# Two-layer trunk mixing retention and biased attention with gated per-layer embeddings

A Trainium2 kernel in Tile, and a series of changes to it. Each change is traced through the code, then its result is given.

The kernel runs two layers over 256 rows of width 1024, each projecting eight weight blocks, mixing them by attention and by retention, and adding gated results into `x_t`. Weights reach SBUF in a lane order made by `laned`, are split into rounded parts `hi` and `lo`, and are multiplied as three matmuls whose moving operand `columns` reads back in natural column order. A build-time model, `Flow`, keeps a clock per engine and slot counts per tag; generator chains name an engine, a cost and the slots they need, and `pick` chooses the earliest step, the lowest key first among those ready, for `lay` to lay. The order in which steps are laid is the order in which instructions are issued, and the framework derives the semaphores from the tiles each instruction reads and writes. The first query weights come in eight blocks, block 0 in two column halves loaded by `first_block(0)` and `late_columns`, and `first_rows` consumes them.

## The inputs

The reference program's inputs, by name, type and shape:

~~~text
x: float32 [1, 256, 1024]
p: float32 [2, 1, 256, 256]
norm_g: float32 [2, 1024]
w_in: float32 [2, 1024, 4096]
ret_norm_g: float32 [2, 512]
q_norm_g: float32 [2, 128]
k_norm_g: float32 [2, 128]
rel_bias: float32 [32, 4]
w_out: float32 [2, 1024, 1024]
w_ple: float32 [2, 256, 1024]
ple_norm_g: float32 [2, 1024]
w_ple_gate: float32 [2, 1024, 1024]
~~~

## The kernel

This version passes the check below. Parts that the changes do not touch are left out, as marked.

~~~python
import collections
import math
from contextlib import ExitStack
import numpy as np
import concourse.bass as bass
import concourse.tile as tile
from concourse import mybir
from concourse._compat import with_exitstack
F32 = mybir.dt.float32
F32R = mybir.dt.float32r
U16 = mybir.dt.uint16
AF = mybir.ActivationFunctionType
ALU = mybir.AluOpType
AX = mybir.AxisListType
P = 128
D = 1024
S = 256
MT = S // P
KT = D // P
DEPTH = 2
H = 4
DH = 128
GW = 512
PLE = 256
N_BUCKETS = 32
MAX_DISTANCE = 2048
ROPE_THETA = 10000.0
EPS = 1e-6
NEG_INF = -1e30
RQ, RK, RV, RZ, MQ, MK, MV, MZ = range(8)
ORDER = (MQ, MK, RQ, RK, MZ, MV, RV, RZ)
WARM = 9
SPAN = 384
C_ROT = 0
C_DEC = MT * 2 * DH
C_END = C_DEC + H * 256
BLOCK = GW + S
Q_NG = 0
Q_RG = Q_NG + DEPTH * KT
Q_QG = Q_RG + DEPTH * H
Q_KG = Q_QG + DEPTH
Q_END = Q_KG + DEPTH
FIRST = 2 * S + Q_END
EARLY = {0: FIRST, "late": S, ("K", 0): GW, 1: BLOCK, ("K", 1): GW, **{k: BLOCK for k in range(2, KT)}}
PE, ACT, DVE, POOL, SP = range(5)
ROW = 0.227
LANES, LINE = 4, 4
TILE = 12 * ROW
HOP = 0.15
TURN = 0
AHEAD = 1.6
U_BUFS, W_BUFS, T_BUFS = 3, 2, 3
BUFS = dict(T=T_BUFS, V=1, G=1, PS=1)
S_BUFS, H_BUFS = 8, 5
LIFT = {("gen", 38): 4.0, ("rope", 3): -7.0, ("gen", 4): -4.0, ("gate", 1): 1.0, ("hr1", 3): 2.0}
class Chain:
    count = collections.Counter()
    def __init__(self, gen, key, at):
        self.gen, self.key, self.ready, self.done, self.on = gen, key, at, False, None
        self.name = gen.__name__, Chain.count[gen.__name__]
        Chain.count[gen.__name__] += 1
        self.next()
    def due(self):
        return (self.key() if callable(self.key) else self.key) + LIFT.get(self.name, 0.0)
    def next(self):
        try:
            self.want = next(self.gen)
        except StopIteration:
            self.want, self.done = None, True
class Mark:
    done, ready = False, 0.0
class Flow:
    def __init__(self, slots):
        self.clock = {PE: 0.0, ACT: 3.0, DVE: 1.0, POOL: 1.0, SP: 0.7}
        self.dma = 0.0
        self.live = []
        self.free_at = {k: [0.0] * n for k, n in slots.items()}
        self.lent, self.lending = [], False
        self.loaded, self.after_turn = 0.0, False
        self.end = 0.0
    def begin(self, gen, key, at=None):
        c = Chain(gen, key, self.clock[PE] + HOP if at is None else at)
        if not c.done:
            self.live.append(c)
        return c
    def reach(self, mark):
        mark.done, mark.ready = True, self.end
    def soon(self, slack):
        return self.clock[PE] + slack
    def can(self, c):
        eng, cost, take, after, mb = c.want
        r = c.ready if c.on in (None, eng) else c.ready + HOP
        for w in after:
            if not w.done:
                return None
            r = max(r, w.ready + HOP)
        for s in take:
            if not self.free_at[s]:
                return None
            r = max(r, min(self.free_at[s]))
        if mb is None:
            return r
        r = max(r, self.dma - self.backlog())
        if mb and callable(c.key) and r < c.due():
            for o in self.live:
                if o.want[0] == SP and o.want[4] == TURN:
                    t = self.can(o)
                    if t is not None and t < r + AHEAD:
                        r = max(r, t + 1.3)
        return r
    def backlog(self):
        return 9.0 if self.dma < 14 else 1.6 if self.dma < 60 else 0.7
    def pick(self):
# ... lines 114 to 118 left out
        best = None
        for eng, cs in by.items():
            start = max(self.clock[eng], min(r for r, _ in cs))
            if best is None or start < best[0]:
                best = start, eng, cs
        if best is None:
            return None
        start, eng, cs = best
        return start, min((c for r, c in cs if r <= start), key=Chain.due)
    def lay(self, start, c):
        eng, cost, take, after, mb = c.want
        for s in take:
            t = min(self.free_at[s])
            self.free_at[s].remove(t)
            self.got = None
            for i, (at, names) in enumerate(self.lent):
                if s == "w" and at == t:
                    self.got = self.lent.pop(i)[1]
                    break
        if eng == POOL and start - self.clock[POOL] > 1.5:
            cost += 0.9
        self.end = self.clock[eng] = start + cost
        c.ready, c.on = self.end, eng
        if mb is not None:
            rate = 3.3 if self.dma < 11 else 2.5
            if mb and self.after_turn:
                self.dma += 0.1
            self.after_turn = not mb
            self.dma = max(self.dma, start + (1.3 if mb else 1.0)) + (rate * mb if mb else 1.4)
            c.ready = self.dma + (0.9 if mb else 0.65)
            if mb:
                self.loaded = start
            else:
                c.ready += 0.75 * max(0.0, self.loaded + 2.6 - start)
        c.next()
        if c.done:
            self.live.remove(c)
    def free(self, name, at=None):
        self.free_at[name].append(self.end if at is None else at)
    def lend(self, *names):
        t = self.end + 1e-6 * len(self.lent)
        for n in names:
            t = max(t, min(self.free_at[n]))
            self.free_at[n].remove(min(self.free_at[n]))
        self.back(names, t)
    def back(self, names, at):
        if names is None:
            self.free("w", at)
        elif self.lending:
            at += 1e-7
            self.free("w", at)
            self.lent.append((at, names))
        else:
            for n in names:
                self.free(n, at)
    def run(self):
        while (p := self.pick()) is not None and p[0] <= self.clock[PE]:
            self.lay(*p)
    def row(self, us):
        self.run()
        self.clock[PE] += us
    def force(self):
        p = self.pick()
        assert p is not None, [c.want for c in self.live]
        self.lay(*p)
    def need(self, c):
        while not c.done:
            self.force()
        self.clock[PE] = max(self.clock[PE], c.ready + HOP)
    def take(self, name):
        while not self.free_at[name]:
            self.force()
        t = min(self.free_at[name])
        self.free_at[name].remove(t)
        self.clock[PE] = max(self.clock[PE], t)
    def drain(self):
        while self.live:
            self.force()
def ask(eng, cost, take=(), after=(), mb=None):
    return eng, cost, take, after, mb
@with_exitstack
def tile_hybrid_trunk(ctx: ExitStack, tc: tile.TileContext, early, x, pT, ple_g, rel_bias,
                      w_in, w_out, w_ple, w_gate, consts, out):
    nc = tc.nc
    E_ = mybir.EngineType
    ctx.enter_context(tc.manual_schedule(engines={E_.PE, E_.SP, E_.Activation, E_.DVE, E_.Pool}))
    def pool(name, bufs, space=None):
        kw = {} if space is None else {"space": space}
        return ctx.enter_context(tc.tile_pool(name=name, bufs=bufs, **kw))
    Chain.count.clear()
    flow = Flow(dict(wst=S_BUFS, w=H_BUFS, tmp=4, tok=3, u16=U_BUFS, w16=W_BUFS, T=T_BUFS, PS=1, V=1, G=1, K2=1, Q2=1, acc=4, mix=4))
    cp = pool("cp", 1)
    cq = pool("cq", 1)
    wst_p = pool("wst", S_BUFS)
    wh_p = pool("wh", H_BUFS)
    wl_p = pool("wl", H_BUFS)
    cr = pool("cr", 1)
    act_p = pool("act", 2)
    cs = pool("cs", 1)
    xp = pool("xp", 1)
    big = pool("big", T_BUFS)
    tmp_p = pool("tmp", 4)
    tok_p = pool("tok", 3)
    sm = pool("sm", 4)
    acc_p = pool("acc", 4, bass.MemoryType.PSUM)
    mix_p = pool("mix", 4, bass.MemoryType.PSUM)
    dram = pool("dram", 1, bass.MemoryType.DRAM)
    def small(n, name):
        return sm.tile([P, n], F32, name=name)
    par = cp.tile([P, Q_END], F32, name="par")
    warm = small(1, "warm")
    nc.vector.memset(warm, 0.0)
    nc.scalar.activation(warm, warm, AF.Tanh)
    ones = nc.const_aps.tensor(1.0, (P, GW), mybir.dt.bfloat16)
    ps0 = mix_p.tile([P, GW], F32, name="mix")
    for i in range(WARM):
        nc.tensor.matmul(ps0, ones[:, :P], ones, start=True, stop=True)
    flow.clock[PE] = 4.3
    x_t = xp.tile([P, MT, D], F32, name="x_t")
    cst = cp.tile([P, C_END], F32, name="cst")
    neghalf = cq.tile([P, 8], F32, name="neghalf")
    nc.vector.memset(neghalf, -0.5)
    rb = cr.tile([H, N_BUCKETS], F32, name="rb")
    cq.tile([P, 16], F32, name="gap")
    cs.tile([P, 32], F32, name="gap")
    nc.scalar.dma_start(rb, rel_bias)
    qkg = cq.tile([P, DEPTH], F32, name="qkg")
    rot = cst[:, C_ROT:C_DEC].rearrange("p (m t d) -> p m t d", m=MT, t=2)
    dec = cst[:, C_DEC:C_END].rearrange("p (h n) -> p h n", h=H)
    tbias = cp.tile([P, H, S], F32, name="tb")
    def load(dst, src, mb, after=()):
        def gen():
            yield ask(SP, 0.45, after=after, mb=mb)
            nc.sync.dma_start(dst(), src())
            yield ask(SP, 0.0)
        return gen()
    class Stage:
        all, skip = [], 0
        def __init__(self, src):
            self.names = [None, None]
            self.i = len(Stage.all)
            Stage.all.append(self)
            self.parts = [None, None]
            self.chains = [None, None]
            self.src = src
            self.lead = [9.3] * 2
            if src is not None:
                for c in range(self.skip, 2):
                    self.chains[c] = flow.begin(self.gen(c), lambda c=c: due(2 * self.i + c) - self.lead[c], 0.0)
        def gen(self, c):
            yield ask(SP, 0.42, take=("wst",), mb=0.5)
            s = wst_p.tile([P, 2, GW], F32, name="wst")
# ... lines 271 to 274 left out
            if names == ("K2",):
                both = big.tile([P, 2, 2, GW], F32R, name="K2", bufs=1)
                hi, lo = both[:, 0], both[:, 1]
            else:
                hi, lo = (big.tile([P, 2, GW], F32R, name=n, bufs=BUFS[n]) for n in names) if names else (
                    wh_p.tile([P, 2, GW], F32R, name="wh"), wl_p.tile([P, 2, GW], F32R, name="wl"))
# ... lines 281 to 286 left out
        def part(self, c):
            now[0] = max(now[0], 2 * self.i + c)
            flow.need(self.chains[c])
            return self.parts[c]
        def free(self, c):
            flow.back(self.names[c], flow.clock[PE])
    now = [0]
    def due(i):
        return flow.clock[PE] + (i - now[0]) * TILE
    class Parts:
        def __init__(self):
            self.both = act_p.tile([P, KT, 2, S], F32R, name="a")
            self.hi, self.lo = self.both[:, :, 0], self.both[:, :, 1]
            self.made = {}
        def of(self, m, k):
            return (v[:, k, m * P:(m + 1) * P] for v in (self.hi, self.lo))
        def need(self, m, k):
            if (m, k) in self.made:
                flow.need(self.made.pop((m, k)))
    def columns(w, sl):
        t0, t1 = sl.start // P, sl.stop // P
        return bass.AP(tensor=w.tensor, offset=w.offset + (LANES - 1 - t0) * LINE,
                       ap=[w.ap[0], [-LINE, t1 - t0], [LANES * LINE, P // LINE], [1, LINE]])
    def lanes(w):
        return columns(w, slice(0, GW))
    def mm3(ps, a, m, k, stage, kk, start, stop, cols=slice(0, GW)):
        a.need(m, k)
        wh, wl = stage.part(kk // 2)[kk % 2]
        ah, al = a.of(m, k)
        flow.row(3 * ROW * (1.0 if cols.stop - cols.start == GW else 0.53))
        wh, wl = columns(wh, cols), columns(wl, cols)
        nc.tensor.matmul(ps, ah, wh, start=start, stop=False)
        nc.tensor.matmul(ps, ah, wl, start=False, stop=False)
        nc.tensor.matmul(ps, al, wh, start=False, stop=stop)
    def bank(pool, name):
        flow.take(name)
        return pool.tile([P, GW], F32, name=name)
    groups = []
    def tick():
        while groups:
            conds, fn, banks, margin = groups[0]
            cs = [c for f in conds for c in f()]
            if any(c is None for c in cs) or not all(c.done and c.ready + margin <= flow.clock[PE] for c in cs):
                return
            if sum(t + (0 if conds else margin) <= flow.clock[PE] for t in flow.free_at["mix"]) < banks:
                return
            groups.pop(0)
            fn()
    def force_groups():
        while groups:
            conds, fn, *_ = groups.pop(0)
            for f in conds:
                for c in f():
                    flow.need(c)
            fn()
    a0 = Parts()
    gains = {}
    def early_block(key):
        at = sum(EARLY[k] for k in list(EARLY)[:list(EARLY).index(key)])
        return early[:, at:at + EARLY[key]]
    def first_block(k, home, at):
        b = home[:, at:at + BLOCK]
        w = b[:, :GW] if k else home[:, at:at + 2 * FIRST].rearrange("p (t n) -> p t n", t=2)[:, :, :S].rearrange("p t (l n) -> p t l n", n=2 * LINE)
        src = b[:, GW:] if k else home[:, at + S:at + 2 * S]
        n = BLOCK if k else FIRST
        yield ask(SP, 0.43, mb=n / 2048)
        nc.sync.dma_start(home[:, at:at + n], early_block(k))
        yield ask(ACT, 0.62 if k else 0.36, take=() if k % 2 else ("w",))
        if k == 0:
            gains["g"] = home[:, at + 2 * S:at + FIRST]
            nc.gpsimd.tensor_copy(par, gains["g"])
        if k % 2 == 0:
            firsts["w"] = wh_p.tile([P, 2, GW], F32R, name="wh"), wl_p.tile([P, 2, GW], F32R, name="wl")
        hi, lo = firsts[k, "w"] = [v[:, k % 2] for v in firsts["w"]]
        if k:
            nc.scalar.copy(hi, w)
            firsts[k, "lo"] = flow.begin(first_low(k, w, hi, lo), k - 19.7, flow.end + HOP)
        else:
            firsts["split"] = [v.rearrange("p (l t n) -> p t l n", t=2, n=2 * LINE) for v in (hi, lo)]
            nc.scalar.copy(firsts["split"][0][:, 0], w[:, 0])
        g = gains["g"][:, Q_NG + k:Q_NG + k + 1]
        if k < 3:
            yield ask(DVE, 0.35)
            nc.vector.tensor_scalar(a0.hi[:, k], src, g, None, op0=ALU.mult)
        else:
            yield ask(ACT, 0.45)
            nc.scalar.activation(a0.hi[:, k], src, AF.Copy, scale=g)
        firsts[k, "a"] = flow.begin(first_input(k, src, g), k - (19.6 if k else 19.9), flow.end)
    def late_columns(home):
        w = home[:, :2 * FIRST].rearrange("p (t n) -> p t n", t=2)[:, :, :S]
        yield ask(SP, 0.43, mb=S / 2048)
        nc.sync.dma_start(w[:, 1], early_block("late"))
        w = w.rearrange("p t (l n) -> p t l n", n=2 * LINE)
        yield ask(ACT, 0.36)
        hi, lo = firsts["split"]
        nc.scalar.copy(hi[:, 1], w[:, 1])
        firsts[0, "lo"] = flow.begin(first_low(0, w, hi, lo), -19.7, flow.end + HOP)
    def key_block(k):
        yield ask(SP, 0.43, take=() if k else ("wst",), mb=0.25)
        if not k:
            firsts["K"] = wst_p.tile([P, 2, GW], F32, name="wst")
        src = firsts["K"][:, k]
        nc.sync.dma_start(src, early_block(("K", k)))
        yield ask(ACT, 0.62 if k else 0.36, take=() if k else ("w",))
        if not k:
            firsts["Kw"] = wh_p.tile([P, 2, GW], F32R, name="wh"), wl_p.tile([P, 2, GW], F32R, name="wl")
# ... lines 393 to 396 left out
        else:
            firsts["K", k, "half"] = flow.begin(key_half(src, hi, lo), -19.65, flow.end - 0.36)
            nc.scalar.copy(hi[:, :S], src[:, :S])
    def key_half(src, hi, lo):
        yield ask(DVE, 0.35)
        nc.vector.tensor_copy(hi[:, S:], src[:, S:])
        firsts["K", 0, "lo"] = flow.begin(key_low(0, src, hi, lo), -19.6, flow.end + HOP)
    def key_low(k, src, hi, lo):
        yield ask(DVE, 0.605)
        nc.vector.tensor_tensor(lo, src, hi.bitcast(F32), op=ALU.subtract)
        if k:
            flow.free("wst")
    def first_done(k):
        firsts["left", k] = firsts.get(("left", k), 2) - 1
        if k >= 4 and not firsts["left", k]:
            flow.free("wst")
    def first_low(k, w, hi, lo):
        yield ask(DVE, 0.605)
        nc.vector.tensor_tensor(lo, w, hi.bitcast(F32), op=ALU.subtract)
        first_done(k)
    def first_input(k, src, g):
        yield ask(DVE, 0.4)
        nc.vector.scalar_tensor_tensor(a0.lo[:, k], src, g, a0.hi[:, k].bitcast(F32),
                                       op0=ALU.mult, op1=ALU.subtract)
        first_done(k)
    firsts = {}
    class FirstStage(Stage):
        def __init__(self, src, skip):
            self.skip = skip
            super().__init__(src)
    def first_rows(k, ps, start, stop, key=()):
        now[0] = max(now[0], k // 2 + (k > 1))
        flow.need(firsts[key + (k,)])
        wh, wl = firsts[key + (k, "w")]
        if key + (k, "half") in firsts:
            flow.need(firsts[key + (k, "half")])
        rows = [(("lo", "hi"), wh, (k, "a")), (("hi", "lo"), wl, key + (k, "lo"))]
        order = [(("hi", "hi"), wh, None)] + (rows if k == 0 or key else rows[::-1])
        for i, (which, w, c) in enumerate(order):
            if c:
                flow.need(firsts[c])
            halves = k + i == 0 and not key
            for j, sl in enumerate([slice(S, GW), slice(0, S)] if halves else [slice(0, GW)]):
                if j:
                    flow.need(firsts["late"])
                for m in range(MT):
                    flow.row(0.12 if halves else ROW)
                    nc.tensor.matmul(ps[m][:, sl], (a0.lo if which[0] == "lo" else a0.hi)[:, k, m * P:(m + 1) * P],
                                     columns(w, sl), start=start and i + j == 0, stop=stop and i == 2)
    def first_blocks():
        home, at = act_p.tile([P, KT, 2, S], F32, name="a").rearrange("p k t s -> p (k t s)"), 0
        for k in range(KT):
            if k >= 4:
                flow.take("wst")
                home, at = wst_p.tile([P, 2, GW], F32, name="wst").rearrange("p k n -> p (k n)"), 0
            firsts[k,] = flow.begin(first_block(k, home, at), k - 20.0, 0.0)
            if k == 0:
                firsts["late"] = flow.begin(late_columns(home), -19.95, 0.0)
            if k < 2:
                firsts["K", k] = flow.begin(key_block(k), k - 19.5, 0.0)
            at += BLOCK if k else 2 * FIRST
    first_blocks()
    S_IN, S_OUT, S_PLE, S_GATE = {}, {}, {}, {}
    PF, PH, GB = {}, {}, {}
# ... lines 461 to 474 left out
    L_X = flow.begin(load(lambda: x_t, lambda: x, 1.0), 20.2, 0.0)
    bd = dram.tile([H, SPAN], F32, name="bd")
    bt = tbias.rearrange("p h s -> p (h s)")[:H, :SPAN]
    def bias():
# ... lines 479 to 489 left out
        yield ask(POOL, 2.0)
        yield ask(SP, 0.39, mb=1.2)
        shifts = bass.AP(tensor=bd.tensor, offset=bd.offset, ap=[[1, P], [SPAN, H], [1, S]])
        nc.sync.dma_start(tbias, shifts)
        yield ask(SP, 0.0)
    L_B = flow.begin(bias(), 44.7, 3.0)
    L_ROT = flow.begin(load(lambda: cst[:, :C_DEC], lambda: consts[:, :C_DEC], 0.25), 22.9, 0.0)
    L_DEC = flow.begin(load(lambda: cst[:, C_DEC:], lambda: consts[:, C_DEC:], 0.5), 75.0, 60.0)
    def halves(src, name):
        yield ask(ACT, 0.95, take=("u16",))
        u = tok_p.tile([P, 2, GW], U16, name="u16", bufs=U_BUFS)
        nc.scalar.copy(u, src.bitcast(U16).rearrange("p (n t) -> p t n", t=2))
        if name:
            flow.free(name)
        return u
    def turned(u, raw, take=()):
        yield ask(SP, 1.25, take=("w16",), mb=TURN)
        w = tok_p.tile([P, 2, 4, P], U16, name="w16", bufs=W_BUFS)
        nc.sync.dma_start(w.rearrange("p t h k -> p (t h) k"), u.rearrange("p t n -> p (t n)"),
                          transpose=True)
        dst = None
        for t in range(2):
            yield ask(DVE, 0.35, take=() if t else take)
            if not t:
                flow.free("u16")
                dst = raw()
            v = dst[:, t]
            nc.vector.tensor_copy(v, w[:, t].rearrange("p (h b) k -> p h (b k)", h=v.shape[1]))
        flow.free("w16")
    def to_parts(a, m, k0, u, g=None):
        box = []
        def raw():
            box.append(tmp_p.tile([P, GW], F32, name="tmp"))
            return box[0].bitcast(U16).rearrange("p (j k t) -> p t j k", j=4, t=2)
# ... lines 524 to 534 left out
    def made(a, m, k0, c):
        for k in range(k0, k0 + 4):
            a.made[m, k] = c
        return c
    def rsqrt(dst, src, scale, us):
        n = src.shape[-1]
        t = small(8, "rs_t")
        yield ask(DVE, 0.1)
        nc.vector.tensor_scalar(t[:, :n], src, scale, EPS, op0=ALU.mult, op1=ALU.add)
        yield ask(POOL, us)
        nc.gpsimd.tensor_tensor(dst, t[:, :n], neghalf[:, :n], op=ALU.pow)
    def squares(srcs, t, bank=None):
        for j, s in enumerate(srcs):
            yield ask(ACT, 0.62, take=("tmp",))
            junk = tmp_p.tile([P, GW], F32, name="tmp")
            nc.scalar.activation(junk, s, AF.Square, accum_out=t[:, j:j + 1])
            flow.free("tmp")
    def summed(t):
        r = small(1, "ssq1")
        yield ask(DVE, 0.1)
        nc.vector.tensor_tensor(r, t[:, 0:1], t[:, 1:2], op=ALU.add)
        return r
    E, ST_X = {}, {}
    DONE = [[[Mark() for _ in range(2)] for _ in range(MT)] for _ in range(DEPTH)]
    def x_stats(l, m, after=()):
        t = small(2, "ssq")
        yield ask(ACT, 0.0, after=after)
        yield from squares([x_t[:, m, :GW], x_t[:, m, GW:]], t)
        ss = yield from summed(t)
        e = small(1, "epsx")
        yield ask(DVE, 0.1)
        nc.vector.tensor_scalar(e, ss, EPS / D, EPS * EPS, op0=ALU.mult, op1=ALU.add)
        ST_X[l, m, "e"] = e
        ST_X[l, m] = flow.begin(x_scale(l, m, ss), flow.soon(4 if l else 0.3), flow.end)
    def x_scale(l, m, ss):
        r, h, r2 = (small(1, n) for n in ("rstd", "hr", "rstd2"))
        yield from rsqrt(r, ss, 1.0 / D, 0.55)
        yield ask(DVE, 0.1)
        nc.vector.tensor_scalar(h, r, 0.5, None, op0=ALU.mult)
        yield ask(DVE, 0.1)
        nc.vector.tensor_tensor(r2, r, r, op=ALU.mult)
        ST_X[l, m, "v"] = r, h, r2
    def embed(l):
# ... lines 578 to 580 left out
        E[l] = xp.tile([P, MT, D], F32, name="E")
# ... lines 582 to 609 left out
    L_PF, L_GB = {}, {}
    def load_p(l):
        if not l:
            PF["all"] = cp.tile([P, DEPTH, 2, S], F32, name="pf")
            L_PF["all"] = flow.begin(load(lambda: PF["all"], lambda: pT, 0.5), flow.soon(20))
        PF[l], L_PF[l] = PF["all"][:, l], L_PF["all"]
        GB[l] = cp.tile([P, D], F32, name="gb")
        L_GB[l] = flow.begin(load(lambda: GB[l], lambda: ple_g[l][None, :].to_broadcast([P, D]), 0.5),
                             flow.soon(25))
        ph = cp.tile([P, 2, S], F32R, name="ph")
        pl = cp.tile([P, 2, S], F32R, name="pl")
        def split():
            yield ask(ACT, 0.53, after=(L_PF[l],))
            nc.scalar.copy(ph, PF[l])
            yield ask(DVE, 0.605)
            nc.vector.tensor_tensor(pl, PF[l], ph.bitcast(F32), op=ALU.subtract)
        PH[l] = ph, pl, flow.begin(split(), flow.soon(60))
    def layer(l, aT):
        last = l == DEPTH - 1
        T, TC, V, G, VC, GC = {}, {}, {}, {}, {}, {}
        K2, Q2 = {}, {}
        VA = {g: Mark() for g in (MV, RV)}
        def stats(m):
            return ST_X[l, m, "v"]
        def need_stats(m):
            return (ST_X[l, m],)
        def to_heads(name, m, u, scale=None):
            def raw():
                if name not in T:
                    T[name] = big.tile([P, H, S], F32, name="T")
                return T[name].bitcast(U16).rearrange("p h (k t) -> p t h k", t=2)[:, :, :, m * P:(m + 1) * P]
            yield from turned(u, raw, () if m else ("T",))
            t = slice(m * P, (m + 1) * P)
            src = T[name][:, :, t]
            TC[name, m].key += 13.9 if name in (MQ, MK) else 12.7
            if name == MQ and not m:
                yield ask(ACT, 0.64)
                nc.scalar.activation(src, src, AF.Copy, scale=scale)
            elif name in (MK, RQ):
                yield ask(ACT, 0.53, take=() if m else ("K2",))
                if not m:
                    K2[name] = big.tile([P, 2, H, S], F32R, name="K2", bufs=1)
                hi, lo = (K2[name][:, i, :, t] for i in range(2))
                nc.scalar.copy(hi, src)
                yield ask(DVE, 0.605)
                nc.vector.tensor_tensor(lo, src, hi.bitcast(F32), op=ALU.subtract)
            elif (name, m) in ((MQ, 1), (RK, 0)):
                yield ask(ACT, 0.64, take=("Q2",))
                both = big.tile([P, 2, H, P], F32R, name="Q2", bufs=1)
                hi, lo = Q2[name] = both[:, 0], both[:, 1]
                if scale is None:
                    nc.scalar.copy(hi, src)
                else:
                    nc.scalar.activation(hi, src, AF.Copy, scale=scale)
                yield ask(DVE, 0.605)
                if scale is None:
                    nc.vector.tensor_tensor(lo, src, hi.bitcast(F32), op=ALU.subtract)
                else:
                    nc.vector.scalar_tensor_tensor(lo, src, scale, hi.bitcast(F32), op0=ALU.mult, op1=ALU.subtract)
        def qk_norm(g, m, ps):
            ss = small(H, "qss")
            yield ask(ACT, 0.255, take=("tmp",))
            junk = tmp_p.tile([P, GW], F32, name="tmp")
# ... lines 673 to 684 left out
            o = tok_p.tile([P, GW], F32, name="tok")
# ... lines 686 to 690 left out
        def rope(g, m, ps):
# ... lines 692 to 695 left out
            t = tmp_p.tile([P, GW], F32, name="tmp")
            o = tok_p.tile([P, GW], F32, name="tok")
# ... lines 698 to 700 left out
            nc.vector.tensor_tensor(ov, src[:, :, ::-1], sin, op=ALU.mult)
            flow.free("acc" if l or g == RK else "mix")
            TC[g, m].key += 20.1
            yield ask(DVE, 0.605)
            nc.vector.tensor_tensor(o, o, t, op=ALU.add)
            flow.free("tmp")
            u = yield from halves(o, "tok")
            yield from to_heads(g, m, u)
        def value(g, m, ps):
            yield ask(ACT, 0.585, take=() if m else ("V",), after=need_stats(m) + ((VA[g],) if m else ()))
            if not m:
                V[g] = big.tile([P, MT, GW], F32, name="V", bufs=1)
                flow.reach(VA[g])
            nc.scalar.activation(V[g][:, m], ps, AF.Copy, scale=stats(m)[0 if g == MV else 2])
            flow.free("acc")
        def gate(g, m, ps):
            yield ask(ACT, 0.59, take=("tmp",), after=need_stats(m))
            th = tmp_p.tile([P, GW], F32, name="tmp")
            nc.scalar.activation(th, ps, AF.Tanh, scale=stats(m)[1])
            yield ask(DVE, 0.605, take=() if m else ("G",))
            if not m:
                G[g] = big.tile([P, MT, GW], F32, name="G", bufs=1)
            nc.vector.scalar_tensor_tensor(G[g][:, m], th, 1.0, ps, op0=ALU.add, op1=ALU.mult)
            flow.free("acc")
            flow.free("tmp")
        def after_proj(g, m, ps):
            fn, slack = {MQ: (qk_norm, -1.0 if l else -5.8), MK: (qk_norm, -4.1 if l else 1.1), RQ: (rope, 8.2),
                         RK: (rope, 0), MZ: (gate, 2.6), MV: (value, 3.2), RV: (value, -4.2), RZ: (ret_gate, -6.2)}[g]
            c = flow.begin(fn(g, m, ps), flow.soon(slack))
            {MV: VC, RV: VC, MZ: GC, RZ: GC}.get(g, TC)[g, m] = c
            if g == RZ:
                YC[m, 0] = made(yT, m, 0, c)
        def project(gs, by_m=False, pre=None):
            ps = pre or {}
            for half in range(2):
# ... lines 736 to 750 left out
        def probs(m, h0, per, ps):
# ... lines 752 to 754 left out
            s = tok_p.tile([P, GW], F32, name="tok")
# ... lines 756 to 768 left out
        def three(ps, w, x):
            for i, (a, b) in enumerate(((0, 0), (0, 1), (1, 0))):
                nc.tensor.matmul(ps, w[a], x[b], start=i == 0, stop=i == 2)
        def moba_scores():
            q, k = T[MQ], T[MK]
            flow.take("PS")
            box["PT"] = big.tile([P, H, S + P], F32, name="PS", bufs=1)
            for m in range(MT):
                DEN[m] = small(H, "den")
            for m, h0, per in ((0, 0, 4), (1, 0, 2), (1, 2, 2)):
                n = (m + 1) * P
                ps = bank(mix_p, "mix")
                psv = ps.rearrange("p (h t) -> p h t", h=per)
                for h in range(h0, h0 + per):
                    if m:
                        flow.row(0.36)
                        three(psv[:, h - h0], [v[:, h] for v in Q2[MQ]], [K2[MK][:, i, h] for i in range(2)])
                    else:
                        flow.row(0.22)
                        nc.tensor.matmul(psv[:, h], q[:, h, :P], k[:, h, :P], start=True, stop=True)
                PC[m, h0] = flow.begin(probs(m, h0, per, ps), flow.soon(-1.4))
            for n in ("T", "T", "K2", "Q2"):
                flow.free(n, flow.clock[PE])
        def pv(m, lhs, v):
            ps = bank(mix_p, "mix")
            for h in range(H):
                for b in range(m + 1):
                    flow.row(0.22)
                    nc.tensor.matmul(ps[:, h * DH:(h + 1) * DH], lhs(h, m, b),
                                     v[:, b, h * DH:(h + 1) * DH], start=b == 0, stop=b == m)
            return ps
        yT, YC = Parts(), {}
        def moba_y(m, ps):
# ... lines 802 to 807 left out
            y = tok_p.tile([P, GW], F32, name="tok")
# ... lines 809 to 819 left out
        def moba_out():
            for m in range(MT):
                ps = pv(m, lambda h, m, b: box["PT"][:, h, (m + b) * P:(m + b + 1) * P], V[MV])
                YC[m, 4] = made(yT, m, 4, flow.begin(moba_y(m, ps), flow.soon(3.1)))
            flow.free("PS", flow.clock[PE])
            flow.free("V", flow.clock[PE])
            ret_scores_own()
        SC, RO, RC = {}, {}, {}
        def decayed(h0, n, cols, ps):
            yield ask(DVE, 0.605, after=(L_DEC,))
            nc.vector.tensor_tensor(box["ST"][:, h0:h0 + n, cols], ps.rearrange("p (h t) -> p h t", h=n),
                                    dec[:, h0:h0 + n, :GW // n], op=ALU.mult)
            flow.free("mix")
        def ret_scores_own():
            q, k = T[RQ], T[RK]
            flow.take("PS")
            box["ST"] = big.tile([P, H, S + P], F32, name="PS", bufs=1)
            ps = bank(mix_p, "mix")
            for h in range(H):
                flow.row(0.22)
                nc.tensor.matmul(ps[:, h * P:(h + 1) * P], k[:, h, P:], q[:, h, P:], start=True, stop=True)
            SC["own"] = flow.begin(decayed(0, H, slice(S, S + P), ps), flow.soon(4.9))
            for n in ("T", "T"):
                flow.free(n, flow.clock[PE])
        def ret_scores():
            for h0 in range(0, H, 2):
                ps = bank(mix_p, "mix")
                for h in range(h0, h0 + 2):
                    flow.row(0.36)
                    three(ps[:, (h - h0) * S:(h - h0 + 1) * S], [v[:, h] for v in Q2[RK]],
                          [K2[RQ][:, i, h] for i in range(2)])
                SC[h0] = flow.begin(decayed(h0, 2, slice(0, S), ps), flow.soon(4.2))
            for n in ("K2", "Q2"):
                flow.free(n, flow.clock[PE])
        def ret_norm(m, ps):
            st = sm.tile([P, H, 6], F32, name="bst")
            mv = sm.tile([P, H, 2], F32, name="bmv")
# ... lines 857 to 869 left out
            for h in range(H):
                sl = slice(h * DH, (h + 1) * DH)
                yield ask(ACT, 0.19, take=() if m or h else ("T",))
                if "all" not in RO:
                    RO["all"] = big.tile([P, H, S], F32, name="T").rearrange("p h s -> p (h s)")
# ... lines 875 to 878 left out
        def ret_out():
            for m in range(MT):
                ps = pv(m, lambda h, m, b: box["ST"][:, h, S:] if b else box["ST"][:, h, m * P:(m + 1) * P], V[RV])
                RC[m] = flow.begin(ret_norm(m, ps), flow.soon(9.6))
            flow.free("PS", flow.clock[PE])
            flow.free("V", flow.clock[PE])
            flow.lending = True
            flow.lend("T", "T")
            flow.lend("V", "PS")
            flow.lend("K2")
        def ret_tanh(m, ps, mark):
            yield ask(ACT, 0.59, take=("tmp",), after=need_stats(m))
            mark.tile = tmp_p.tile([P, GW], F32, name="tmp")
            nc.scalar.activation(mark.tile, ps, AF.Tanh, scale=stats(m)[1])
            flow.reach(mark)
        def ret_gate(g, m, ps):
# ... lines 895 to 899 left out
            y = tok_p.tile([P, GW], F32, name="tok")
# ... lines 901 to 909 left out
            yield from to_parts(yT, m, 0, u, par[:, Q_RG + l * H:Q_RG + (l + 1) * H])
        def both(d, *keys):
            return lambda: [d.get((g, m)) for g in keys for m in range(MT)]
        groups.append(([both(TC, MQ, MK), lambda: [L_B]], moba_scores, 3, 2.9))
# ... lines 914 to 952 left out
        SQ = [small(2, "sq") for _ in range(MT)]
        def added(m, n, ps):
            xs = x_t[:, m, n * GW:(n + 1) * GW]
            yield ask(DVE, 0.605)
            nc.vector.tensor_tensor(xs, ps, xs, op=ALU.add)
            flow.free("acc")
            u = yield from halves(xs, None)
            flow.begin(squared(m, n, xs), flow.soon(3 + 2 * m), flow.end)
            yield from to_parts(x1T, m, n * 4, u)
        def squared(m, n, xs):
            yield from squares([xs], SQ[m][:, n:n + 1])
            flow.reach(SQD[m][n])
        SQD = [[Mark() for _ in range(2)] for _ in range(MT)]
        HR = {}
        def hr1(m):
            s = small(1, "ssq1")
            yield ask(DVE, 0.15, after=SQD[m])
            nc.vector.tensor_tensor(s, SQ[m][:, 0:1], SQ[m][:, 1:2], op=ALU.add)
            r, h = small(1, "r1"), small(1, "hr1")
            yield from rsqrt(r, s, 1.0 / D, 0.55)
            yield ask(DVE, 0.1)
            nc.vector.tensor_scalar(h, r, 0.5, None, op0=ALU.mult)
            HR[m, "v"] = h
        for m in range(MT):
            for n in range(2):
# ... lines 978 to 982 left out
                made(x1T, m, n * 4, flow.begin(added(m, n, acc[m][n]), flow.soon(-5.8)))
            HR[m] = flow.begin(hr1(m), flow.soon(4))
        embed(l)
        if not last:
            aN = Parts()
        def gated(ps, m, c0, width, n):
            sl = slice(c0, c0 + width)
            f = width / GW
            yield ask(ACT, 0.06 + 0.5 * f, take=("tmp",), after=(HR[m],))
            th = tmp_p.tile([P, GW], F32, name="tmp")[:, :width]
            nc.scalar.activation(th, ps, AF.Tanh, scale=HR[m, "v"])
            flow.free("acc")
            yield ask(DVE, 0.06 + 0.55 * f, after=(ST_X[l, m, "E"],))
            nc.vector.scalar_tensor_tensor(th, th, 1.0, E[l][:, m, sl], op0=ALU.add, op1=ALU.mult)
            yield ask(DVE, 0.06 + 0.55 * f)
            nc.vector.tensor_tensor(x_t[:, m, sl], x_t[:, m, sl], th, op=ALU.add)
            flow.free("tmp")
            flow.reach(DONE[l][m][n])
            if last and n:
                yield ask(SP, 0.35, mb=width / 2048)
                nc.sync.dma_start(out[m * P:(m + 1) * P, sl], x_t[:, m, sl])
            elif last and m:
                yield ask(SP, 0.35, after=(DONE[l][0][0],), mb=0.5)
# ... lines 1006 to 1032 left out
def _constants():
    f = np.float32
    c = np.zeros((P, C_END), f)
    half = DH // 2
    inv = np.power(f(ROPE_THETA), -np.arange(half, dtype=f) / f(half)).astype(f)
    ang = (np.arange(S, dtype=f)[:, None] * inv[None, :]).astype(f)
    cos, sin = np.cos(ang).astype(f), np.sin(ang).astype(f)
    rot = np.stack([np.concatenate([cos, cos], 1), np.concatenate([-sin, sin], 1)], 1)
    c[:, C_ROT:C_DEC] = rot.reshape(MT, P, 2 * DH).transpose(1, 0, 2).reshape(P, -1)
    rel = np.arange(S)[None, :] - np.arange(P)[:, None]
    for h in range(H):
        lg = np.log1p(-2.0 ** (-5.0 - h))
        d = np.where(rel >= 0, np.exp(lg * np.maximum(rel, 0)), 0.0) * DH ** -0.5
        c[:, C_DEC + h * S:C_DEC + (h + 1) * S] = d
    return c
def _bucket(dist):
    exact = N_BUCKETS // 2
    if dist < exact:
        return dist
    return min(exact + int(math.log(dist / exact) / math.log(MAX_DISTANCE / exact) * (N_BUCKETS - exact)),
               N_BUCKETS - 1)
def kernel(**inputs):
    import concourse.bacc as bacc
    from concourse.bass_utils import run_bass_kernel_spmd as run
    a = {k: np.ascontiguousarray(v) for k, v in inputs.items()}
    x = a["x"][0]
    consts = _constants()
    def laned(w):
        return w.reshape(*w.shape[:-1], -1, LANES, P // LINE, LINE)[..., ::-1, :, :].swapaxes(-3, -2).reshape(w.shape)
    def rows(w, n, half):
        L, K, N = w.shape
        t = laned(w).reshape(L, half, K // P // half, P, N // n, n)
        return np.ascontiguousarray(t.transpose(0, 4, 1, 3, 2, 5))
    def cols(g):
        return g.reshape(-1, P).T
    w_in = rows(a["w_in"], GW, 2)
    xT = x.T.reshape(2, KT // 2, P, S)
    blocks = np.concatenate([w_in[0, MQ].transpose(0, 2, 1, 3), xT], 3).reshape(KT, P, BLOCK)
    gains = np.concatenate([cols(a["norm_g"]), cols(a["ret_norm_g"]), cols(a["q_norm_g"]),
                            cols(a["k_norm_g"])], 1)
    early = {k: blocks[k] for k in range(1, KT)}
    sides = blocks[0][:, :GW].reshape(P, -1, 2, 2 * LINE).transpose(0, 2, 1, 3).reshape(P, 2, S)
    early[0] = np.concatenate([sides[:, 0], blocks[0][:, GW:], gains], 1)
    early["late"] = sides[:, 1]
    early |= {("K", k): w_in[0, MK, 0][:, k] for k in range(2)}
    w_ple = laned(a["w_ple"]).reshape(DEPTH, 2, P, 2, GW).transpose(0, 2, 3, 1, 4).reshape(DEPTH, P, 4, GW)
    arrays = {
        "early": np.concatenate([early[k] for k in EARLY], 1),
        "x": x.reshape(MT, P, D).transpose(1, 0, 2),
        "pT": a["p"][:, 0].transpose(0, 2, 1).reshape(DEPTH, 2, P, S).transpose(2, 0, 1, 3),
        "ple_g": a["ple_norm_g"],
        "rel_bias": a["rel_bias"].T,
        "w_in": w_in,
        "w_out": rows(a["w_out"], GW, 2),
        "w_ple": w_ple,
        "w_gate": rows(a["w_ple_gate"], GW, 2),
        "consts": consts,
    }
    nc = bacc.Bacc("TRN2", target_bir_lowering=False, num_devices=1)
    maps, args = {}, []
    for name, v in arrays.items():
        v = np.ascontiguousarray(v)
        maps[f"in_{name}"] = v
        args.append(nc.dram_tensor(f"in_{name}", v.shape, mybir.dt.from_np(v.dtype), kind="ExternalInput").ap())
    args.append(nc.dram_tensor("out_0", (S, D), F32, kind="ExternalOutput").ap())
    with tile.TileContext(nc, schedule_with_timeline_sim=True) as tc:
        tile_hybrid_trunk(tc, *args)
    r = run(nc, [maps], core_ids=[0])
    return r.results[0]["out_0"].reshape(1, S, D)
~~~

## The check

Each version is built for the chip and then run in the instruction-level simulator with its race detector on. The run must end, and the outputs must be finite and agree with the reference within bounds. A version can fail by a data race (a PSUM bank conflict among them), a semaphore race, a deadlock, NaN or inf, wrong values, a read of memory that it has not written, or a refusal by the build. The simulator fills memory that was never written with NaN and refuses most reads of bytes that still belong to an earlier tile. Tile gives a tile its slot at its first write; tiles of one tag take their slots in the order in which the code first writes them, while other ready work may be reordered; a deadlock over slots is found when the kernel is built.

## Change 1, to the kernel above

~~~diff
--- before.py
+++ after.py
@@ -436,13 +436,13 @@
             if c:
                 flow.need(firsts[c])
             halves = k + i == 0 and not key
-            for j, sl in enumerate([slice(S, GW), slice(0, S)] if halves else [slice(0, GW)]):
+            for j, sl in enumerate([slice(0, S), slice(S, GW)] if halves else [slice(0, GW)]):
                 if j:
                     flow.need(firsts["late"])
                 for m in range(MT):
                     flow.row(0.12 if halves else ROW)
                     nc.tensor.matmul(ps[m][:, sl], (a0.lo if which[0] == "lo" else a0.hi)[:, k, m * P:(m + 1) * P],
-                                     columns(w, sl), start=start and i + j == 0, stop=stop and i == 2)
+                                     w[:, sl], start=start and i + j == 0, stop=stop and i == 2)
     def first_blocks():
         home, at = act_p.tile([P, KT, 2, S], F32, name="a").rearrange("p k t s -> p (k t s)"), 0
         for k in range(KT):
~~~

The change swaps the order of the two column halves of block 0 in `first_rows` and reads the weights there as `w[:, sl]` instead of `columns(w, sl)`. Two things are to be checked: whether `w[:, sl]` yields the weight columns in the order that `ps[m][:, sl]` stands for, and whether the half read before `flow.need(firsts["late"])` lies wholly in bytes already written.

`laned` puts column `t*128 + g*4 + n` at position `g*16 + (3-t)*4 + n`. `columns` undoes this: it starts at `(LANES - 1 - t0) * LINE` and steps by `-LINE` over tiles and by 16 over groups. `w[:, sl]` walks the positions upward. Position 0 holds column 384, position 4 holds 256, position 16 holds 388, so `ps[m]` columns 0, 4 and 16 receive those, for all eight blocks of `MQ`. A column's head is its index divided by 128, as the `[P, 2, 4, P]` tile in `turned` takes it, so each head now mixes four.

The half read first, positions 0 to 255, includes places 8 to 15 of 16 groups, which `late_columns` writes. On `Flow`'s clocks the late copy on ACT starts at 4.33, while block 0's DVE step, after an ACT step ending at 4.28 plus `HOP`, starts at 4.43. `flow.need(firsts[key + (k,)])` waits for that DVE step, so the late copy is issued earlier and the bytes are written.

They are valid weights under wrong column numbers. `mm3` still uses `columns`, so nothing undoes the permutation, and layer 0's queries are wrong.

Verdict: it gives wrong values.

Result: the version gave wrong values.

~~~text
output 0 (1, 256, 1024): relative error 2.118e-01 (under 2e-2 is asked for); farthest at (0, 127, 977): -4.344796180725098 for -10.561500549316406
~~~

## Change 2, to the kernel above

~~~diff
--- before.py
+++ after.py
@@ -1,4 +1,3 @@
-import collections
 import math
 from contextlib import ExitStack
 import numpy as np
@@ -52,16 +51,10 @@
 U_BUFS, W_BUFS, T_BUFS = 3, 2, 3
 BUFS = dict(T=T_BUFS, V=1, G=1, PS=1)
 S_BUFS, H_BUFS = 8, 5
-LIFT = {("gen", 38): 4.0, ("rope", 3): -7.0, ("gen", 4): -4.0, ("gate", 1): 1.0, ("hr1", 3): 2.0}
 class Chain:
-    count = collections.Counter()
     def __init__(self, gen, key, at):
         self.gen, self.key, self.ready, self.done, self.on = gen, key, at, False, None
-        self.name = gen.__name__, Chain.count[gen.__name__]
-        Chain.count[gen.__name__] += 1
         self.next()
-    def due(self):
-        return (self.key() if callable(self.key) else self.key) + LIFT.get(self.name, 0.0)
     def next(self):
         try:
             self.want = next(self.gen)
@@ -101,7 +94,7 @@
         if mb is None:
             return r
         r = max(r, self.dma - self.backlog())
-        if mb and callable(c.key) and r < c.due():
+        if mb and callable(c.key) and r < c.key():
             for o in self.live:
                 if o.want[0] == SP and o.want[4] == TURN:
                     t = self.can(o)
@@ -124,7 +117,7 @@
         if best is None:
             return None
         start, eng, cs = best
-        return start, min((c for r, c in cs if r <= start), key=Chain.due)
+        return start, min((c for r, c in cs if r <= start), key=lambda c: c.key() if callable(c.key) else c.key)
     def lay(self, start, c):
         eng, cost, take, after, mb = c.want
         for s in take:
@@ -205,7 +198,6 @@
     def pool(name, bufs, space=None):
         kw = {} if space is None else {"space": space}
         return ctx.enter_context(tc.tile_pool(name=name, bufs=bufs, **kw))
-    Chain.count.clear()
     flow = Flow(dict(wst=S_BUFS, w=H_BUFS, tmp=4, tok=3, u16=U_BUFS, w16=W_BUFS, T=T_BUFS, PS=1, V=1, G=1, K2=1, Q2=1, acc=4, mix=4))
     cp = pool("cp", 1)
     cq = pool("cq", 1)
@@ -376,7 +368,6 @@
         w = home[:, :2 * FIRST].rearrange("p (t n) -> p t n", t=2)[:, :, :S]
         yield ask(SP, 0.43, mb=S / 2048)
         nc.sync.dma_start(w[:, 1], early_block("late"))
-        w = w.rearrange("p t (l n) -> p t l n", n=2 * LINE)
         yield ask(ACT, 0.36)
         hi, lo = firsts["split"]
         nc.scalar.copy(hi[:, 1], w[:, 1])
@@ -436,7 +427,7 @@
             if c:
                 flow.need(firsts[c])
             halves = k + i == 0 and not key
-            for j, sl in enumerate([slice(S, GW), slice(0, S)] if halves else [slice(0, GW)]):
+            for j, sl in enumerate([slice(0, S), slice(S, GW)] if halves else [slice(0, GW)]):
                 if j:
                     flow.need(firsts["late"])
                 for m in range(MT):
~~~

The change removes `LIFT` and the chain names, drops a `rearrange` of `w` in `late_columns`, and swaps the order of block 0's halves in `first_rows`. Two things are to be checked: whether the half read before `flow.need(firsts["late"])` is the half that `first_block` has written, and whether `w` in `late_columns` still matches the views in `firsts["split"]` element for element.

`columns(w, slice(0, S))` starts at offset 12 and steps back by 4 once: places 8 to 15 of each 16-wide group. `first_block(0)` writes places 0 to 7, so the half now read first belongs to `late_columns`. SP lays block 0 at 0.7 and the late load at 1.13; their data is ready at 3.77 and 4.18, or 3.92 and 4.33 on ACT. Block 0's ACT step ends at 4.28 and its DVE step starts at 4.43, after the late copy's 4.33. `flow.need(firsts[key + (k,)])` waits for that DVE step, so the late copy is issued before any of these matmuls, and the read is tracked behind it. `LIFT` named neither chain; for the chains it did name, `can` still asks for free slots and finished `after` chains whatever the key. The first half's `start` clears the bank's bits, so the second half overwrites, as the Trainium skill's PSUM page states.

In `late_columns`, `w[:, 1]` is 256 consecutive elements and `hi[:, 1]` is 32 groups of 8. The skill's SBUF page describes an operand as a start address with step and count pairs; both walks have 256 elements, and element `l*8 + n` meets `(l, n)`. `first_low` pairs 2×256 with 2×32×8 likewise.

Verdict: it passes the check.

Result: the version passed the check.

## Change 3, to the kernel above

This one passes the check and is taken as given; a later change starts from it.

~~~diff
--- before.py
+++ after.py
@@ -51,8 +51,8 @@
 AHEAD = 1.6
 U_BUFS, W_BUFS, T_BUFS = 3, 2, 3
 BUFS = dict(T=T_BUFS, V=1, G=1, PS=1)
-S_BUFS, H_BUFS = 8, 5
-LIFT = {("gen", 38): 4.0, ("rope", 3): -7.0, ("gen", 4): -4.0, ("gate", 1): 1.0, ("hr1", 3): 2.0}
+S_BUFS, H_BUFS = 9, 5
+LIFT = {}
 class Chain:
     count = collections.Counter()
     def __init__(self, gen, key, at):
@@ -215,6 +215,7 @@
     cr = pool("cr", 1)
     act_p = pool("act", 2)
     cs = pool("cs", 1)
+    ct = pool("ct", 1)
     xp = pool("xp", 1)
     big = pool("big", T_BUFS)
     tmp_p = pool("tmp", 4)
@@ -240,7 +241,8 @@
     nc.vector.memset(neghalf, -0.5)
     rb = cr.tile([H, N_BUCKETS], F32, name="rb")
     cq.tile([P, 16], F32, name="gap")
-    cs.tile([P, 32], F32, name="gap")
+    cs.tile([P, 48], F32, name="gap")
+    ct.tile([P, 48], F32, name="gap")
     nc.scalar.dma_start(rb, rel_bias)
     qkg = cq.tile([P, DEPTH], F32, name="qkg")
     rot = cst[:, C_ROT:C_DEC].rearrange("p (m t d) -> p m t d", m=MT, t=2)
@@ -309,12 +311,15 @@
                        ap=[w.ap[0], [-LINE, t1 - t0], [LANES * LINE, P // LINE], [1, LINE]])
     def lanes(w):
         return columns(w, slice(0, GW))
+    def line_half(w, c0):
+        return bass.AP(tensor=w.tensor, offset=w.offset + c0 + (LANES - 1) * LINE,
+                       ap=[w.ap[0], [-LINE, LANES], [LANES * LINE, S // LANES // LINE], [1, LINE]])
     def mm3(ps, a, m, k, stage, kk, start, stop, cols=slice(0, GW)):
         a.need(m, k)
         wh, wl = stage.part(kk // 2)[kk % 2]
         ah, al = a.of(m, k)
-        flow.row(3 * ROW * (1.0 if cols.stop - cols.start == GW else 0.53))
-        wh, wl = columns(wh, cols), columns(wl, cols)
+        flow.row(3 * ROW * (cols.stop - cols.start) / GW)
+        wh, wl = (lanes(w) if cols.stop - cols.start == GW else line_half(w, cols.start) for w in (wh, wl))
         nc.tensor.matmul(ps, ah, wh, start=start, stop=False)
         nc.tensor.matmul(ps, ah, wl, start=False, stop=False)
         nc.tensor.matmul(ps, al, wh, start=False, stop=stop)
@@ -376,7 +381,6 @@
         w = home[:, :2 * FIRST].rearrange("p (t n) -> p t n", t=2)[:, :, :S]
         yield ask(SP, 0.43, mb=S / 2048)
         nc.sync.dma_start(w[:, 1], early_block("late"))
-        w = w.rearrange("p t (l n) -> p t l n", n=2 * LINE)
         yield ask(ACT, 0.36)
         hi, lo = firsts["split"]
         nc.scalar.copy(hi[:, 1], w[:, 1])
@@ -655,7 +659,7 @@
                 nc.vector.tensor_tensor(lo, src, hi.bitcast(F32), op=ALU.subtract)
             elif (name, m) in ((MQ, 1), (RK, 0)):
                 yield ask(ACT, 0.64, take=("Q2",))
-                both = big.tile([P, 2, H, P], F32R, name="Q2", bufs=1)
+                both = cs.tile([P, 2, H, P], F32R, name="Q2")
                 hi, lo = Q2[name] = both[:, 0], both[:, 1]
                 if scale is None:
                     nc.scalar.copy(hi, src)
@@ -781,7 +785,7 @@
                 psv = ps.rearrange("p (h t) -> p h t", h=per)
                 for h in range(h0, h0 + per):
                     if m:
-                        flow.row(0.36)
+                        flow.row(0.342)
                         three(psv[:, h - h0], [v[:, h] for v in Q2[MQ]], [K2[MK][:, i, h] for i in range(2)])
                     else:
                         flow.row(0.22)
@@ -845,7 +849,7 @@
             for h0 in range(0, H, 2):
                 ps = bank(mix_p, "mix")
                 for h in range(h0, h0 + 2):
-                    flow.row(0.36)
+                    flow.row(0.342)
                     three(ps[:, (h - h0) * S:(h - h0 + 1) * S], [v[:, h] for v in Q2[RK]],
                           [K2[RQ][:, i, h] for i in range(2)])
                 SC[h0] = flow.begin(decayed(h0, 2, slice(0, S), ps), flow.soon(4.2))
@@ -990,7 +994,11 @@
             f = width / GW
             yield ask(ACT, 0.06 + 0.5 * f, take=("tmp",), after=(HR[m],))
             th = tmp_p.tile([P, GW], F32, name="tmp")[:, :width]
-            nc.scalar.activation(th, ps, AF.Tanh, scale=HR[m, "v"])
+            if last and n and width == GW:
+                nc.scalar.activation(th.rearrange("p (s t n) -> p s t n", s=2, t=LANES),
+                                     ps.rearrange("p (t s n) -> p s t n", s=2, t=LANES), AF.Tanh, scale=HR[m, "v"])
+            else:
+                nc.scalar.activation(th, ps, AF.Tanh, scale=HR[m, "v"])
             flow.free("acc")
             yield ask(DVE, 0.06 + 0.55 * f, after=(ST_X[l, m, "E"],))
             nc.vector.scalar_tensor_tensor(th, th, 1.0, E[l][:, m, sl], op0=ALU.add, op1=ALU.mult)
@@ -1057,11 +1065,11 @@
     a = {k: np.ascontiguousarray(v) for k, v in inputs.items()}
     x = a["x"][0]
     consts = _constants()
-    def laned(w):
-        return w.reshape(*w.shape[:-1], -1, LANES, P // LINE, LINE)[..., ::-1, :, :].swapaxes(-3, -2).reshape(w.shape)
-    def rows(w, n, half):
+    def laned(w, runs=P // LINE):
+        return w.reshape(*w.shape[:-1], -1, LANES, runs, LINE)[..., ::-1, :, :].swapaxes(-3, -2).reshape(w.shape)
+    def rows(w, n, half, runs=P // LINE):
         L, K, N = w.shape
-        t = laned(w).reshape(L, half, K // P // half, P, N // n, n)
+        t = laned(w, runs).reshape(L, half, K // P // half, P, N // n, n)
         return np.ascontiguousarray(t.transpose(0, 4, 1, 3, 2, 5))
     def cols(g):
         return g.reshape(-1, P).T
@@ -1075,6 +1083,8 @@
     early[0] = np.concatenate([sides[:, 0], blocks[0][:, GW:], gains], 1)
     early["late"] = sides[:, 1]
     early |= {("K", k): w_in[0, MK, 0][:, k] for k in range(2)}
+    w_gate = rows(a["w_ple_gate"], GW, 2)
+    w_gate[DEPTH - 1, 1] = rows(a["w_ple_gate"][DEPTH - 1:], GW, 2, P // LINE // 2)[0, 1]
     w_ple = laned(a["w_ple"]).reshape(DEPTH, 2, P, 2, GW).transpose(0, 2, 3, 1, 4).reshape(DEPTH, P, 4, GW)
     arrays = {
         "early": np.concatenate([early[k] for k in EARLY], 1),
@@ -1085,10 +1095,10 @@
         "w_in": w_in,
         "w_out": rows(a["w_out"], GW, 2),
         "w_ple": w_ple,
-        "w_gate": rows(a["w_ple_gate"], GW, 2),
+        "w_gate": w_gate,
         "consts": consts,
     }
-    nc = bacc.Bacc("TRN2", target_bir_lowering=False, num_devices=1)
+    nc = bacc.Bacc("TRN2", target_bir_lowering=False, num_devices=1, dynamic_dma_scratch_size=4096)
     maps, args = {}, []
     for name, v in arrays.items():
         v = np.ascontiguousarray(v)
~~~

## Change 4, to the kernel above

~~~diff
--- before.py
+++ after.py
@@ -362,8 +362,8 @@
             nc.scalar.copy(hi, w)
             firsts[k, "lo"] = flow.begin(first_low(k, w, hi, lo), k - 19.7, flow.end + HOP)
         else:
-            firsts["split"] = [v.rearrange("p (l t n) -> p t l n", t=2, n=2 * LINE) for v in (hi, lo)]
-            nc.scalar.copy(firsts["split"][0][:, 0], w[:, 0])
+            nc.scalar.copy(hi[:, :S], w[:, 0])
+            firsts["split"] = [v.rearrange("p (t n) -> p t n", t=2) for v in (hi, lo)]
         g = gains["g"][:, Q_NG + k:Q_NG + k + 1]
         if k < 3:
             yield ask(DVE, 0.35)
@@ -376,7 +376,6 @@
         w = home[:, :2 * FIRST].rearrange("p (t n) -> p t n", t=2)[:, :, :S]
         yield ask(SP, 0.43, mb=S / 2048)
         nc.sync.dma_start(w[:, 1], early_block("late"))
-        w = w.rearrange("p t (l n) -> p t l n", n=2 * LINE)
         yield ask(ACT, 0.36)
         hi, lo = firsts["split"]
         nc.scalar.copy(hi[:, 1], w[:, 1])
~~~

The change stores block 0's two weight sides in `hi` and `lo` as contiguous halves instead of interleaved groups, and drops the matching `rearrange` in `late_columns`. Two things are to be checked: whether `columns(w, sl)` in `first_rows` selects from this layout the columns that `ps[m][:, sl]` stands for, and whether the matmuls before `flow.need(firsts["late"])` read only the bytes written as `hi[:, :S]`.

`columns(w, sl)` reads column `t*128 + g*4 + n` at position `g*16 + (3-t)*4 + n`. The host's first side keeps places 0 to 7 of each 16-wide group, packed by 8, and the new code copies it unspread to positions 0 to 255, with the other side at 256 to 511. Column 260 (t = 2, g = 1) is read at position 20, which is group 2, place 4 of the first side: column 264. Column 0 is read at position 12, which holds column 260. From g = 16 on, columns 256 to 511 are read out of the side that holds columns 0 to 255. `lo` has the same layout, so its product is misplaced alike.

The matmuls before `flow.need(firsts["late"])` read places 0 to 7 of 32 groups, up to position 503, so half of them lie beyond `hi[:, :S]`. The late copy starts on ACT at 4.33 on `Flow`'s clocks, ahead of block 0's DVE step at 4.43, for which `flow.need(firsts[key + (k,)])` waits. Those bytes are therefore written.

Every read finds data, but block 0, one eighth of layer 0's query contraction, is summed into wrong columns.

Verdict: it gives wrong values.

Result: the version gave wrong values.

~~~text
output 0 (1, 256, 1024): relative error 1.630e-01 (under 2e-2 is asked for); farthest at (0, 184, 499): 1.1143805980682373 for -3.9083051681518555
~~~

## Change 5, on top of change 3

~~~diff
--- before.py
+++ after.py
@@ -318,11 +318,10 @@
         a.need(m, k)
         wh, wl = stage.part(kk // 2)[kk % 2]
         ah, al = a.of(m, k)
-        flow.row(3 * ROW * (cols.stop - cols.start) / GW)
-        wh, wl = (lanes(w) if cols.stop - cols.start == GW else line_half(w, cols.start) for w in (wh, wl))
-        nc.tensor.matmul(ps, ah, wh, start=start, stop=False)
-        nc.tensor.matmul(ps, ah, wl, start=False, stop=False)
-        nc.tensor.matmul(ps, al, wh, start=False, stop=stop)
+        flow.row(3 * ROW * (1.0 if cols.stop - cols.start == GW else 0.53))
+        nc.tensor.matmul(ps, ah, wh[:, cols], start=start, stop=False)
+        nc.tensor.matmul(ps, ah, wl[:, cols], start=False, stop=False)
+        nc.tensor.matmul(ps, al, wh[:, cols], start=False, stop=stop)
     def bank(pool, name):
         flow.take(name)
         return pool.tile([P, GW], F32, name=name)
@@ -351,7 +350,7 @@
         return early[:, at:at + EARLY[key]]
     def first_block(k, home, at):
         b = home[:, at:at + BLOCK]
-        w = b[:, :GW] if k else home[:, at:at + 2 * FIRST].rearrange("p (t n) -> p t n", t=2)[:, :, :S].rearrange("p t (l n) -> p t l n", n=2 * LINE)
+        w = b[:, :GW] if k else home[:, at:at + 2 * FIRST].rearrange("p (t n) -> p t n", t=2)[:, :, :S]
         src = b[:, GW:] if k else home[:, at + S:at + 2 * S]
         n = BLOCK if k else FIRST
         yield ask(SP, 0.43, mb=n / 2048)
@@ -367,8 +366,8 @@
             nc.scalar.copy(hi, w)
             firsts[k, "lo"] = flow.begin(first_low(k, w, hi, lo), k - 19.7, flow.end + HOP)
         else:
-            firsts["split"] = [v.rearrange("p (l t n) -> p t l n", t=2, n=2 * LINE) for v in (hi, lo)]
-            nc.scalar.copy(firsts["split"][0][:, 0], w[:, 0])
+            nc.scalar.copy(hi[:, :S], w[:, 0])
+            firsts["split"] = [v.rearrange("p (t n) -> p t n", t=2) for v in (hi, lo)]
         g = gains["g"][:, Q_NG + k:Q_NG + k + 1]
         if k < 3:
             yield ask(DVE, 0.35)
@@ -376,11 +375,12 @@
         else:
             yield ask(ACT, 0.45)
             nc.scalar.activation(a0.hi[:, k], src, AF.Copy, scale=g)
-        firsts[k, "a"] = flow.begin(first_input(k, src, g), k - (19.6 if k else 19.9), flow.end)
+        firsts[k, "a"] = flow.begin(first_input(k, src, g), k - (19.6 if k > 1 else 19.9), flow.end)
     def late_columns(home):
         w = home[:, :2 * FIRST].rearrange("p (t n) -> p t n", t=2)[:, :, :S]
         yield ask(SP, 0.43, mb=S / 2048)
         nc.sync.dma_start(w[:, 1], early_block("late"))
+        w = w.rearrange("p t (l n) -> p t l n", n=2 * LINE)
         yield ask(ACT, 0.36)
         hi, lo = firsts["split"]
         nc.scalar.copy(hi[:, 1], w[:, 1])
@@ -435,7 +435,7 @@
         if key + (k, "half") in firsts:
             flow.need(firsts[key + (k, "half")])
         rows = [(("lo", "hi"), wh, (k, "a")), (("hi", "lo"), wl, key + (k, "lo"))]
-        order = [(("hi", "hi"), wh, None)] + (rows if k == 0 or key else rows[::-1])
+        order = [(("hi", "hi"), wh, None)] + (rows if k < 2 or key else rows[::-1])
         for i, (which, w, c) in enumerate(order):
             if c:
                 flow.need(firsts[c])
~~~

The change makes `mm3` slice weights as `w[:, cols]`, stores block 0's sides in contiguous halves of `hi` and `lo`, and reorders block 1's low-part products. Two things are to be checked: whether `wh[:, cols]` and `wl[:, cols]` give product columns in the order later code expects from `laned` weights, and whether `columns(w, sl)` in `first_rows` picks the intended, already written columns.

Apart from `w_gate[DEPTH - 1, 1]`, which has 16 `runs`, the host passes `w_in`, `w_out`, `w_ple` and `w_gate` through `laned` with 32, which puts column `t*128 + g*4 + n` at position `g*16 + (3-t)*4 + n`. At full width `mm3` multiplied `lanes(w)`, which walks the tiles back in order; it now multiplies `wh[:, cols]` and `wl[:, cols]`, position by position. `ps` column 0 receives column 384, column 4 receives 256 and column 16 receives 388. Later code takes natural order: `pv` slices `v[:, b, h * DH:(h + 1) * DH]` as head `h`, and `gated` adds to `x_t[:, m, sl]`. No printed consumer reorders these columns back; the reorder in `gated` for the last `w_gate` half undoes what `lanes` yields, not this order.

In `first_rows`, `columns(w, sl)` expects the interleaved layout, but block 0's sides now lie in contiguous halves. Column 260 is read at position 20, which holds column 264; from group 16 on, the second side is read for columns of the first. The bytes are written, since the late copy starts on ACT at 4.33, before the DVE step at 4.43 that `flow.need` waits for.

This second fault spoils one block of eight in layer 0's queries and stops nothing. The permutation in `mm3` spoils every product that `mm3` makes, so the values are wrong throughout.

Verdict: it gives wrong values.

Result: the version gave wrong values.

~~~text
output 0 (1, 256, 1024): relative error 1.055e+00 (under 2e-2 is asked for); farthest at (0, 128, 19): 20.734134674072266 for -9.828133583068848
~~~
